# Vector-engine reordering around three phase boundaries: the out-projection to FFN step, the embedding-gate to FFN step, and the final post-norm of the last FFN

A Trainium2 kernel in raw Bass, reviewed for correctness before it was run.

## The reference

~~~python
import jax, jax.numpy as jnp
from jax import lax
import numpy as np
D_MODEL = 1024
BATCH = 1
SEQ = 256
DEPTH = 1
N_Q_HEADS = 16
N_KV_HEADS = 2
HEAD_DIM = 64
Q_PER_KV = N_Q_HEADS // N_KV_HEADS
WINDOW = 128
BLOCK = 128
ROPE_THETA = 500000.0
ROPE_DIM = HEAD_DIM // 4
ATTN_W = N_Q_HEADS * HEAD_DIM
KV_W = N_KV_HEADS * HEAD_DIM
CONV_CH = D_MODEL
CONV_WIDTH = 31
D_FF = 2816
PLE_DIM = 256
EPS = 1e-6
NEG_INF = -1e30
SPLIT_SIZES = (ATTN_W, KV_W, KV_W, 2 * CONV_CH, 2 * D_MODEL)
D_IN = sum(SPLIT_SIZES)
def rmsnorm(x, g):
    xf = x.astype(jnp.float32)
    y = xf * lax.rsqrt(jnp.mean(xf * xf, axis=-1, keepdims=True) + EPS) * g.astype(jnp.float32)
    return y.astype(x.dtype)
def layernorm(x, g, b):
    xf = x.astype(jnp.float32)
    mu = jnp.mean(xf, axis=-1, keepdims=True)
    xc = xf - mu
    var = jnp.mean(xc * xc, axis=-1, keepdims=True)
    y = xc * lax.rsqrt(var + EPS) * g.astype(jnp.float32) + b.astype(jnp.float32)
    return y.astype(x.dtype)
def swiglu(h, w_gu, w_down):
    g, u = jnp.split(h @ w_gu, 2, axis=-1)
    return (jax.nn.silu(g) * u) @ w_down
def partial_rope(t, cos, sin):
    half = ROPE_DIM // 2
    t1 = t[..., :half]
    t2 = t[..., half:ROPE_DIM]
    rot = jnp.concatenate([t1 * cos - t2 * sin, t2 * cos + t1 * sin], axis=-1)
    return jnp.concatenate([rot.astype(t.dtype), t[..., ROPE_DIM:]], axis=-1)
def rope_tables(seq):
    inv_freq = ROPE_THETA ** (-jnp.arange(0, ROPE_DIM, 2, dtype=jnp.float32) / ROPE_DIM)
    ang = jnp.arange(seq, dtype=jnp.float32)[:, None] * inv_freq[None, :]
    return jnp.cos(ang)[None, :, None, :], jnp.sin(ang)[None, :, None, :]
def sliding_window_attention(q, k, v, sinks):
    B, S = q.shape[0], q.shape[1]
    nb = S // BLOCK
    qb = q.reshape(B, nb, BLOCK, N_KV_HEADS, Q_PER_KV, HEAD_DIM)
    def band(t):
        tb = t.reshape(B, nb, BLOCK, N_KV_HEADS, HEAD_DIM)
        prev = jnp.concatenate([jnp.zeros_like(tb[:, :1]), tb[:, :-1]], axis=1)
        return jnp.concatenate([prev, tb], axis=2)
    kb, vb = band(k), band(v)
    scale = HEAD_DIM ** -0.5
    s = jnp.einsum('bnqhgd,bnkhd->bnhgqk', qb, kb,
                   preferred_element_type=jnp.float32) * scale
    qi = jnp.arange(BLOCK)[:, None]
    kj = jnp.arange(2 * BLOCK)[None, :]
    delta = qi + BLOCK - kj
    kpos = jnp.arange(nb)[:, None, None] * BLOCK + kj[None] - BLOCK
    valid = (delta >= 0) & (delta < WINDOW) & (kpos >= 0)
    s = jnp.where(valid[None, :, None, None], s, NEG_INF)
    sink = sinks.astype(jnp.float32).reshape(N_KV_HEADS, Q_PER_KV)[None, None, :, :, None, None]
    m = jnp.maximum(jnp.max(s, axis=-1, keepdims=True), sink)
    pr = jnp.exp(s - m)
    denom = jnp.sum(pr, axis=-1, keepdims=True) + jnp.exp(sink - m)
    o = jnp.einsum('bnhgqk,bnkhd->bnqhgd', pr / denom, vb.astype(jnp.float32))
    return o.reshape(B, S, ATTN_W).astype(q.dtype)
def causal_depthwise_conv(u, w_dw, b_dw):
    up = jnp.pad(u, ((0, 0), (CONV_WIDTH - 1, 0), (0, 0)))
    y = lax.conv_general_dilated(up, w_dw[:, None, :], window_strides=(1,), padding='VALID',
                                 dimension_numbers=('NWC', 'WIO', 'NWC'),
                                 feature_group_count=CONV_CH)
    return y + b_dw
def first_inputs(seed: int = 0) -> dict:
    key = jax.random.key(seed)
    ks = jax.random.split(key, 32)
    def nrm(k, shape, scale):
        return jax.random.normal(k, shape, jnp.float32) * scale
    def gain(k, shape):
        return 1.0 + 0.05 * jax.random.normal(k, shape, jnp.float32)
    L = DEPTH
    return {
        "x": nrm(ks[0], (BATCH, SEQ, D_MODEL), 1.0),
        "p": nrm(ks[1], (DEPTH, BATCH, SEQ, PLE_DIM), 1.0),
        "ffn1_norm": gain(ks[2], (L, D_MODEL)),
        "ffn1_wgu": nrm(ks[3], (L, D_MODEL, 2 * D_FF), D_MODEL ** -0.5),
        "ffn1_wdown": nrm(ks[4], (L, D_FF, D_MODEL), D_FF ** -0.5),
        "mix_norm": gain(ks[5], (L, D_MODEL)),
        "w_in": nrm(ks[6], (L, D_MODEL, D_IN), D_MODEL ** -0.5),
        "q_norm": gain(ks[7], (L, HEAD_DIM)),
        "k_norm": gain(ks[8], (L, HEAD_DIM)),
        "sinks": nrm(ks[9], (L, N_Q_HEADS), 0.5),
        "attn_proj": nrm(ks[10], (L, ATTN_W, D_MODEL), ATTN_W ** -0.5),
        "dw_w": nrm(ks[11], (L, CONV_WIDTH, CONV_CH), CONV_WIDTH ** -0.5),
        "dw_b": nrm(ks[12], (L, CONV_CH), 0.02),
        "conv_ln_g": gain(ks[13], (L, CONV_CH)),
        "conv_ln_b": nrm(ks[14], (L, CONV_CH), 0.02),
        "conv_proj": nrm(ks[15], (L, CONV_CH, D_MODEL), CONV_CH ** -0.5),
        "w_out": nrm(ks[16], (L, D_MODEL, D_MODEL), D_MODEL ** -0.5),
        "ffn2_norm": gain(ks[17], (L, D_MODEL)),
        "ffn2_wgu": nrm(ks[18], (L, D_MODEL, 2 * D_FF), D_MODEL ** -0.5),
        "ffn2_wdown": nrm(ks[19], (L, D_FF, D_MODEL), D_FF ** -0.5),
        "ple_proj": nrm(ks[20], (L, PLE_DIM, D_MODEL), PLE_DIM ** -0.5),
        "ple_norm": gain(ks[21], (L, D_MODEL)),
        "ple_gate_norm": gain(ks[22], (L, D_MODEL)),
        "ple_gate_w": nrm(ks[23], (L, D_MODEL, D_MODEL), D_MODEL ** -0.5),
    }
def first_block(x, p, ffn1_norm, ffn1_wgu, ffn1_wdown, mix_norm, w_in, q_norm, k_norm, sinks,
              attn_proj, dw_w, dw_b, conv_ln_g, conv_ln_b, conv_proj, w_out,
              ffn2_norm, ffn2_wgu, ffn2_wdown, ple_proj, ple_norm, ple_gate_norm, ple_gate_w):
    B, S = x.shape[0], x.shape[1]
    cos, sin = rope_tables(S)
    offs = np.cumsum((0,) + SPLIT_SIZES)
    for i in range(DEPTH):
        x = x + 0.5 * swiglu(rmsnorm(x, ffn1_norm[i]), ffn1_wgu[i], ffn1_wdown[i])
        h = rmsnorm(x, mix_norm[i])
        z = h @ w_in[i]
        zq, zk, zv, zc, zg = [z[..., offs[j]:offs[j + 1]] for j in range(len(SPLIT_SIZES))]
        q = rmsnorm(zq.reshape(B, S, N_Q_HEADS, HEAD_DIM), q_norm[i])
        k = rmsnorm(zk.reshape(B, S, N_KV_HEADS, HEAD_DIM), k_norm[i])
        v = zv.reshape(B, S, N_KV_HEADS, HEAD_DIM)
        q = partial_rope(q, cos, sin)
        k = partial_rope(k, cos, sin)
        a = sliding_window_attention(q, k, v, sinks[i]) @ attn_proj[i]
        ca, cb = jnp.split(zc, 2, axis=-1)
        u = ca * jax.nn.sigmoid(cb)
        u = causal_depthwise_conv(u, dw_w[i], dw_b[i])
        c = jax.nn.silu(layernorm(u, conv_ln_g[i], conv_ln_b[i])) @ conv_proj[i]
        ga, gb = jnp.split(zg, 2, axis=-1)
        merged = jax.nn.sigmoid(ga) * a + jax.nn.sigmoid(gb) * c
        x = x + merged @ w_out[i]
        x = x + 0.5 * swiglu(rmsnorm(x, ffn2_norm[i]), ffn2_wgu[i], ffn2_wdown[i])
        e = rmsnorm(p[i] @ ple_proj[i], ple_norm[i])
        gate = jax.nn.sigmoid(rmsnorm(x, ple_gate_norm[i]) @ ple_gate_w[i])
        x = x + gate * e
    return x
N_MOD = 9
GLA_HEADS = 4
GLA_DK = D_MODEL // 2
GLA_DV = D_MODEL
GLA_HK = GLA_DK // GLA_HEADS
GLA_HV = GLA_DV // GLA_HEADS
GLA_RANK = 16
GLA_TAU = 16.0
GLA_CHUNK = 64
FOX_HEADS = 16
FOX_HD = D_MODEL // FOX_HEADS
FOX_W = FOX_HEADS * FOX_HD
Q_BLOCK = 128
SPLITS = (GLA_DK, GLA_DK, GLA_DV, GLA_RANK, GLA_DV, FOX_W, FOX_W, FOX_W, FOX_HEADS, D_MODEL, D_MODEL)
IN_COLS = 2 * GLA_DK + 2 * GLA_DV + GLA_RANK + 3 * FOX_W + FOX_HEADS + 2 * D_MODEL
def rmsnorm_2(x, g):
    xf = x.astype(jnp.float32)
    y = xf * lax.rsqrt(jnp.mean(xf * xf, axis=-1, keepdims=True) + EPS)
    return (y * g.astype(jnp.float32)).astype(x.dtype)
def swiglu_2(h, w_gu, w_dn):
    g, u = jnp.split(h @ w_gu, 2, axis=-1)
    return (jax.nn.silu(g) * u) @ w_dn
def gla_chunked(q, k, v, log_a):
    B, H, T, dk = q.shape
    dv = v.shape[-1]
    C = GLA_CHUNK
    N = T // C
    def to_chunks(a):
        return a.reshape(B, H, N, C, a.shape[-1]).transpose(2, 0, 1, 3, 4)
    qc, kc, vc, gc = to_chunks(q), to_chunks(k), to_chunks(v), to_chunks(log_a)
    causal = jnp.tril(jnp.ones((C, C), dtype=bool))[:, :, None]
    def step(S, inp):
        qi, ki, vi, gi = inp
        b = jnp.cumsum(gi, axis=2)
        o_inter = jnp.einsum('bhtd,bhde->bhte', qi * jnp.exp(b), S)
        diff = b[:, :, :, None, :] - b[:, :, None, :, :]
        decay = jnp.exp(jnp.where(causal, diff, -jnp.inf))
        A = jnp.einsum('bhtd,bhsd,bhtsd->bhts', qi, ki, decay)
        o = o_inter + jnp.einsum('bhts,bhse->bhte', A, vi)
        b_last = b[:, :, -1:, :]
        S_new = jnp.exp(b_last[:, :, 0, :, None]) * S + jnp.einsum(
            'bhsd,bhse->bhde', ki * jnp.exp(b_last - b), vi)
        return S_new, o
    S0 = jnp.zeros((B, H, dk, dv), jnp.float32)
    _, o = lax.scan(step, S0, (qc, kc, vc, gc))
    return o.transpose(1, 2, 0, 3, 4).reshape(B, H, T, dv)
def fox_attention(q, k, v, logf):
    B, H, T, hd = q.shape
    F = jnp.cumsum(logf, axis=-1)
    nb = T // Q_BLOCK
    qb = q.reshape(B, H, nb, Q_BLOCK, hd).transpose(2, 0, 1, 3, 4)
    Fb = F.reshape(B, H, nb, Q_BLOCK).transpose(2, 0, 1, 3)
    kpos = jnp.arange(T)
    scale = hd ** -0.5
    def block(args):
        qi, Fi, i = args
        s = jnp.einsum('bhqd,bhkd->bhqk', qi, k).astype(jnp.float32) * scale
        s = s + Fi[..., None] - F[:, :, None, :]
        qpos = i * Q_BLOCK + jnp.arange(Q_BLOCK)
        s = jnp.where(kpos[None, :] <= qpos[:, None], s, -jnp.inf)
        p = jax.nn.softmax(s, axis=-1)
        return jnp.einsum('bhqk,bhkd->bhqd', p.astype(v.dtype), v)
    o = lax.map(block, (qb, Fb, jnp.arange(nb)))
    return o.transpose(1, 2, 0, 3, 4).reshape(B, H, T, hd)
def token_mixer(h, w_in, w_a2, b_a, b_f, g_gla, w_pa, w_pb, w_out):
    B, T, _ = h.shape
    f32 = jnp.float32
    z = h @ w_in
    cuts = np.cumsum(SPLITS)[:-1].tolist()
    q_a, k_a, v_a, a_low, r_a, q_b, k_b, v_b, f_b, gate_a, gate_b = jnp.split(z, cuts, axis=-1)
    def heads(t, n):
        return t.reshape(B, T, n, -1).transpose(0, 2, 1, 3)
    log_a = jax.nn.log_sigmoid((a_low @ w_a2 + b_a).astype(f32)) / GLA_TAU
    o_a = gla_chunked(heads(q_a.astype(f32) * (GLA_HK ** -0.5), GLA_HEADS),
                      heads(k_a.astype(f32), GLA_HEADS),
                      heads(v_a.astype(f32), GLA_HEADS),
                      heads(log_a, GLA_HEADS))
    o_a = rmsnorm_2(o_a.transpose(0, 2, 1, 3), g_gla.reshape(GLA_HEADS, GLA_HV))
    o_a = o_a.astype(h.dtype).reshape(B, T, GLA_DV) * jax.nn.silu(r_a)
    logf = jax.nn.log_sigmoid((f_b + b_f).astype(f32)).transpose(0, 2, 1)
    o_b = fox_attention(heads(q_b, FOX_HEADS), heads(k_b, FOX_HEADS), heads(v_b, FOX_HEADS), logf)
    o_b = o_b.transpose(0, 2, 1, 3).reshape(B, T, FOX_W)
    merged = jax.nn.sigmoid(gate_a) * (o_a @ w_pa) + jax.nn.sigmoid(gate_b) * (o_b @ w_pb)
    return merged @ w_out
def second_inputs(seed: int = 0) -> dict:
    key = jax.random.key(seed)
    ks = jax.random.split(key, 20)
    L, D = DEPTH, D_MODEL
    nrm = jax.random.normal
    def w(k, shape, fan_in):
        return nrm(k, shape, jnp.float32) * fan_in ** -0.5
    return {
        "x": nrm(ks[0], (BATCH, SEQ, D), jnp.float32),
        "c": nrm(ks[1], (BATCH, D), jnp.float32),
        "w_ada": w(ks[2], (L, D, N_MOD * D), D) * 0.5,
        "b_ada": 0.02 * nrm(ks[3], (L, N_MOD * D), jnp.float32),
        "g_pre": 1.0 + 0.05 * nrm(ks[4], (L, 3, D), jnp.float32),
        "g_post": 1.0 + 0.05 * nrm(ks[5], (L, 3, D), jnp.float32),
        "w_gu1": w(ks[6], (L, D, 2 * D_FF), D),
        "w_dn1": w(ks[7], (L, D_FF, D), D_FF),
        "w_gu2": w(ks[8], (L, D, 2 * D_FF), D),
        "w_dn2": w(ks[9], (L, D_FF, D), D_FF),
        "w_in": w(ks[10], (L, D, IN_COLS), D),
        "w_a2": w(ks[11], (L, GLA_RANK, GLA_DK), GLA_RANK),
        "b_a": 0.1 * nrm(ks[12], (L, GLA_DK), jnp.float32),
        "b_f": 1.0 + 0.1 * nrm(ks[13], (L, FOX_HEADS), jnp.float32),
        "g_gla": 1.0 + 0.05 * nrm(ks[14], (L, GLA_DV), jnp.float32),
        "w_pa": w(ks[15], (L, GLA_DV, D), GLA_DV),
        "w_pb": w(ks[16], (L, FOX_W, D), FOX_W),
        "w_out": w(ks[17], (L, D, D), D),
    }
def second_block(x, c, w_ada, b_ada, g_pre, g_post, w_gu1, w_dn1, w_gu2, w_dn2,
              w_in, w_a2, b_a, b_f, g_gla, w_pa, w_pb, w_out):
    B = x.shape[0]
    for l in range(DEPTH):
        mods = (jax.nn.silu(c) @ w_ada[l] + b_ada[l]).reshape(B, N_MOD, 1, D_MODEL)
        sh1, sc1, gt1, sh2, sc2, gt2, sh3, sc3, gt3 = [mods[:, i] for i in range(N_MOD)]
        h = rmsnorm_2(x, g_pre[l, 0]) * (1 + sc1) + sh1
        x = x + 0.5 * gt1 * rmsnorm_2(swiglu_2(h, w_gu1[l], w_dn1[l]), g_post[l, 0])
        h = rmsnorm_2(x, g_pre[l, 1]) * (1 + sc2) + sh2
        y = token_mixer(h, w_in[l], w_a2[l], b_a[l], b_f[l], g_gla[l], w_pa[l], w_pb[l], w_out[l])
        x = x + gt2 * rmsnorm_2(y, g_post[l, 1])
        h = rmsnorm_2(x, g_pre[l, 2]) * (1 + sc3) + sh3
        x = x + 0.5 * gt3 * rmsnorm_2(swiglu_2(h, w_gu2[l], w_dn2[l]), g_post[l, 2])
    return x
def setup_inputs(seed=0):
    out = dict(first_inputs(seed))
    for name, value in second_inputs(seed + 1).items():
        if name != "x":
            out[name + "_2"] = value
    return out
def reference(
    x, p, ffn1_norm, ffn1_wgu, ffn1_wdown, mix_norm, w_in, q_norm, k_norm, sinks, attn_proj,
    dw_w, dw_b, conv_ln_g, conv_ln_b, conv_proj, w_out, ffn2_norm, ffn2_wgu, ffn2_wdown,
    ple_proj, ple_norm, ple_gate_norm, ple_gate_w, c_2, w_ada_2, b_ada_2, g_pre_2, g_post_2,
    w_gu1_2, w_dn1_2, w_gu2_2, w_dn2_2, w_in_2, w_a2_2, b_a_2, b_f_2, g_gla_2, w_pa_2, w_pb_2,
    w_out_2,
):
    x = first_block(
        x, p, ffn1_norm, ffn1_wgu, ffn1_wdown, mix_norm, w_in, q_norm, k_norm, sinks, attn_proj,
        dw_w, dw_b, conv_ln_g, conv_ln_b, conv_proj, w_out, ffn2_norm, ffn2_wgu, ffn2_wdown,
        ple_proj, ple_norm, ple_gate_norm, ple_gate_w,
    )
    return second_block(
        x, c_2, w_ada_2, b_ada_2, g_pre_2, g_post_2, w_gu1_2, w_dn1_2, w_gu2_2, w_dn2_2, w_in_2,
        w_a2_2, b_a_2, b_f_2, g_gla_2, w_pa_2, w_pb_2, w_out_2,
    )
_drawn_inputs = setup_inputs
def setup_inputs(seed=0):
    import zlib
    import numpy as np
    out = dict(_drawn_inputs(seed))
    spreads = {}
    factors = {'mix_norm': 2.753,
     'q_norm': 8.0,
     'k_norm': 8.0,
     'sinks': 32.934,
     'dw_b': 4.133,
     'conv_ln_g': 3.019,
     'conv_ln_b': 8.0,
     'ffn2_norm': 3.12,
     'ple_gate_norm': 42.515,
     'g_post_2': 12.546,
     'b_a_2': 6.257,
     'b_f_2': 64.0,
     'g_gla_2': 29.6,
     'ple_norm': 6.191,
     'w_pb_2': 4.959}
    for name, (base, spread) in spreads.items():
        noise = np.random.default_rng([zlib.crc32(name.encode()), seed]).standard_normal(out[name].shape)
        drawn = base * np.exp(spread * noise) if base else spread * noise
        out[name] = __import__('jax').numpy.asarray(drawn.astype(out[name].dtype))
    for name, factor in factors.items():
        out[name] = (out[name] * factor).astype(out[name].dtype)
    return out
~~~

## The kernel before

This version passed the check below.

Parts that the change does not touch are left out, as marked.

~~~python
from contextlib import ExitStack
import concourse.bass as bass
from concourse import mybir
F32 = mybir.dt.float32
F32R = mybir.dt.float32r
BF16 = mybir.dt.bfloat16
I32 = mybir.dt.int32
ALU = mybir.AluOpType
ACT = mybir.ActivationFunctionType
AX = mybir.AxisListType.X
P = 128
S = 256
T = S // P
D = 1024
KC = D // P
FF = 2816
FC = FF // P
HALF = 256
UPB = FF // HALF
UNIT = 1024
RING = 8
LEAD = 2
EPS = 1e-6
NEG = -1e30
TAPS = 31
NH = 16
HD = 64
GH = 4
GDK = 128
GDV = 256
LEVELS = [64, 32, 16, 8, 4, 2, 1]
AUG = HD + 2
ROWS = ([("conv_ln_g", 0), ("conv_ln_b", 0),
        ("mix_norm", 0), ("ffn2_norm", 0), ("ple_gate_norm", 0), ("g_pre_2", 0), ("g_pre_2", 1), ("g_pre_2", 2),
        ("c_2", 0)] + [("b_ada_2", m) for m in (0, 1, 3, 4, 6, 7)])
ROW = {}
for _i, (_n, _k) in enumerate(ROWS):
    ROW[(_n, _k)] = _i
NROW = len(ROWS)
C_ID, C_ONES, C_TRI, C_W, C_Z, C_D, C_COS, C_SIN, C_SUM, C_GLA = 0, 128, 256, 384, 512, 640, 768, 784, 800, 928
NGLA = 1 + len(LEVELS)
NCONST = C_GLA + NGLA * P
NF = S + 32
NPAIR = 15
M3 = 64
NFT = 2 * P + M3
C_FT = NCONST
C_FW = C_FT + T * NFT
C_FI = C_FW + NFT
NTABLE = C_FI + 3 * S
# ... lines 51 to 96 left out
def two_blocks(nc, A, consts, out):
    ctx = ExitStack()
    with ctx:
# ... lines 100 to 175 left out
        ARENA = at[0] + (RAW0 - at[0]) % 256
        hid_hi, _, e = place("hid_hi", [P, FC, S], F32R, ARENA)
        hid_lo, _, e = place("hid_lo", [P, FC, S], F32R, e)
        HB = e
        h, _, _ = place("h", [P, T, D], F32, HB)
# ... lines 181 to 244 left out
        ps = ctx.enter_context(nc.psum_tensor("ps", [P, 8, 512], F32))
# ... lines 246 to 255 left out
        def sem(name):
            if name not in sems:
                sems[name] = ctx.enter_context(nc.semaphore(name))
            return sems[name]
        units = []
        MIX = [("qkv", 0), ("qkv", 1), ("qkv", 2), ("conv", 0), ("conv", 1), ("conv", 2), ("conv", 3)]
        MIX += [("gate", i) for i in range(4)]
        MIX_AT = {b: p for p, b in enumerate(MIX)}
        NMIX = 4 * len(MIX)
# ... lines 265 to 280 left out
        def ffn_units(wgu, wdn):
            up = [cols_units(wgu, j * HALF, 2 * HALF, FF + j * HALF) for j in range(UPB)]
            return up[0], row_units(wdn)
        ffn = [None] * 4
        ffn[0] = ffn_units(A["ffn1_wgu"][0], A["ffn1_wdown"][0])
        w_in = A["w_in"][0]
        CA, CB, ZG = 1280, 2304, 3328
# ... lines 288 to 296 left out
        u_cp = row_units(A["conv_proj"][0])
        u_wo = row_units(A["w_out"][0])
        ffn[1] = ffn_units(A["ffn2_wgu"][0], A["ffn2_wdown"][0])
        u_pp = row_units(A["ple_proj"][0])
        u_pg = row_units(A["ple_gate_w"][0])
        ffn[2] = ffn_units(A["w_gu1_2"][0], A["w_dn1_2"][0])
        w_in2 = A["w_in_2"][0]
        M2 = len(units)
# ... lines 305 to 315 left out
        u_wo2 = row_units(A["w_out_2"][0])
        ffn[3] = ffn_units(A["w_gu2_2"][0], A["w_dn2_2"][0])
        NU = len(units)
        count = [0] * RING
# ... lines 320 to 332 left out
        NORM = {"f0": 0, "mix": 1, "f1": 2, "gate": 3, "f2": 4, "mix2": 5, "f3": 6}
        TURN = {"f0": 0, "mix": 1, "att": 2, "merge": 3, "f1": 4, "gate": 5, "f2": 6, "mix2": 7, "oa": 8, "att2": 9, "merge2": 10, "f3": 11}
        ONE_ROW = ["conv_ln_g", "conv_ln_b", "mix_norm", "ffn2_norm", "ple_gate_norm", "c_2"]
        MADE = {"merge": 0, "f2": 1, "mix2": 2, "oa": 3, "merge2": 4, "f3": 5}
        FOLDED = ["f0", "mix", "f1", "gate"]
        SCALE_ROW = {"mix": ("mix_norm", 0), "f1": ("ffn2_norm", 0), "gate": ("ple_gate_norm", 0)}
# ... lines 339 to 343 left out
        MODS = {"f2": 0, "mix2": 1, "f3": 2}
        FFN = ["f0", "f1", "f2", "f3"]
        ROOTS = ["f2_1", "f2_post0", "mix2_0", "f2_post1", "mix2_1", "gla",
                 "mix2_post0", "f3_0", "mix2_post1", "f3_1", "f3_post0", "f3_post1"]
        XQ = 4
        XW = D // XQ
        POST = {"emb": 0, "f2": 1, "mix2": 2, "f3": 3}
        SKEW = 4
        FIRST_TILE = {"f0": 1, "merge": 2, "wo": 3, "f1": 4, "emb": 5, "f2": 7, "merge2": 9, "mix2": 11, "f3": 13}
        def pss_at(key, t, half=1):
            return {"f2": 2, "mix2": 6}[key] + 2 * t + half + 1 if key != "f3" else 10 + t + 1
        def ss_at(key, t, half=1):
            if key == "f2":
                return 9 + half if t == 0 else 11
            return {"mix2": 11, "f3": 15}[key] + 2 * t + half + 1
        def group(key):
            return 4 if key in ("merge", "gate", "merge2") else 2
# ... lines 361 to 364 left out
        LN_BANKS = [6, 7, 4, 5]
        A0 = NMIX - 13
        SPLIT_AT = {0: 0, 1: 1, 2: 2, 7: 3}
        PROD_AT = [22, A0 + 1]
        INV_AT = [28, A0 + 7]
        ADA_F = 24
        MOD_AT = {}
        for f in range(3):
            MOD_AT.update({(f"f{f}", 7): (3 * f,), (f"f{f}", UPB): (3 * f + 1,), (f"f{f}", UPB + 1): (3 * f + 2,)})
        ADA_AT = [0, 0, 0, 2, 4, 5, 7, 8, 10, 12, 14, 16]
        TURN_BANKS = [4, 6, 5, 7]
        ATT_BANKS = [4, 5, 4, 5]
        OA_BANKS = [6, 7, 6, 7]
        A2, OA_AT = 3, 4
        K_BANK, Q_BANKS = 5, [4, 5, 4, 5]
        NSTEP = 2 + len(LEVELS)
# ... lines 381 to 383 left out
        GROUPS = [(0, 4 * i, 4, 1) for i in range(4)] + [(1, 2 * i, 2, 2) for i in range(8)]
        NG = len(GROUPS)
# ... lines 386 to 430 left out
        def _(pool):
# ... lines 432 to 478 left out
            pool.dma_start(fi[:, :, :], consts[:, C_FI:NTABLE].rearrange("p (k n) -> p k n", k=3)).then_inc(sem("inverse_landed"), 16)
            pool.wait_ge(used, ffn[0][1] + FC)
            pool.memset(wraw[:, :], 0.0).then_inc(sem("wraw_cleared"), 1)
            pool.wait_ge(sem("wraw_cleared"), 1)
# ... lines 483 to 491 left out
            load_brow(1)
            pool.wait_ge(used, u_wo)
            pool.dma_start(pin[:, :, :], A["p"][0, 0].rearrange("(t p) d -> p t d", p=P)).then_inc(sem("pin_landed"), 16)
            load_ada(ADA_F + 3, ADA_F + 9)
            pool.dma_start(grow[:, :], A["ple_norm"][0].partition_broadcast(P)).then_inc(sem("grow_landed"), 16)
            load_ada(ADA_F + 9, 2 * ADA_F + 3)
            load_brow(2)
            tile_hi("f2")
            load_ada(2 * ADA_F + 3, 3 * ADA_F)
            tile_hi("mix2")
# ... lines 502 to 508 left out
            pool.dma_start(kb[HD:HD + 1, :, :], Frow[:, 1, :]).then_inc(sem("F_landed"), 16)
            tile_hi("f3")
        @block.scalar
        def _(act):
# ... lines 513 to 578 left out
            def turned_hi(key, hi=a_hi, units_between=False, cs=range(KC)):
                k = TURN[key]
                for c in cs:
# ... lines 582 to 590 left out
                    i.then_inc(sem("act_hi"), 1)
            def folded_tiles(key, ahead=0):
                tile_hi(key, 0)
                w.to(ahead)
                norm_tile(key, 0)
                norm_tile(key, 1)
                tile_hi(key, 1)
            def post_and_norm(prev, key, end):
                done, biases = FIRST_TILE[prev], 4 * (POST[prev] - 1)
                act.wait_ge(sem("first_tile"), done - 1)
                post_squares(0, 0)
                act.wait_ge(sem("first_tile"), done)
                post_squares(0, 1)
                act.wait_ge(sem("pss_ready"), pss_at(prev, 0))
# ... lines 605 to 608 left out
                biased_root(f"{key}_0", ss, 0, 2, biases + 2)
                act.wait_ge(sem("first_tile"), done + 1)
                post_squares(1, 0)
                act.wait_ge(used, end)
# ... lines 613 to 621 left out
            def ffn_part(f):
                up, dn = ffn[f]
                for j in range(UPB):
                    w.to(up + 4 * j + 6)
# ... lines 626 to 645 left out
                if f < 3:
                    act.wait_ge(sem("brow_used"), f + 1)
                    act.activation(m_hi[:, :], acc_m[:, (3 * f + 2) % 2, :], ACT.Copy).then_inc(sem("gate_hi"), 1)
                w.to(dn + FC + (1 if f == 2 else 2))
            def hidden_hi(f, j):
                act.wait_ge(sem("hid_turned"), f * UPB + j + 1)
                act.activation(hid_hi[:, 2 * j:2 * j + 2, :].rearrange("p c n -> p (c n)"), ps[:, 4 + j % 2, :], ACT.Copy)\
                   .then_inc(sem("hid_hi_ready"), 1)
            def weigh2(i):
                n, h0, nh, nk = GROUPS[i]
                L = nk * P
# ... lines 657 to 713 left out
            def weigh(i):
                n, h0, nh, nk = GROUPS[i]
                L = nk * P
# ... lines 717 to 745 left out
            ffn_part(0)
            folded_tiles("mix")
            act.wait_ge(sem("eps_ready"), 1)
            for slot in range(NMIX):
# ... lines 750 to 820 left out
            load_table(ACT.Silu)
            w.to(u_wo + 2)
            tile_hi("merge", 0)
            tile_hi("merge", 1)
            w.to(u_wo + KC + 2)
            folded_tiles("f1")
            ffn_part(1)
            act.wait_ge(sem("pin_turned"), 1)
            act.activation(b_hi[:, 0:2, :].rearrange("p c n -> p (c n)"), ps[:, 4, :], ACT.Copy).then_inc(sem("pin_hi"), 1)
            folded_tiles("gate", ahead=u_pg + 2)
            w.to(u_pg + 6)
            for t in range(T):
# ... lines 833 to 835 left out
            w.to(u_pg + KC)
            act.wait_ge(sem("first_tile"), FIRST_TILE["emb"])
            for n in range(2):
                c = slice(512 * n, 512 * (n + 1))
# ... lines 840 to 848 left out
            act.activation(h[:, 1, :], behind(1), ACT.Sigmoid, scale=rstd[:, 1:2]).then_inc(sem("gate_ready"), 1)
            tile_hi("f2", 0)
            load_table(ACT.Sqrt)
            norm_tile("f2", 1)
            norm_root("f2", 1)
            load_table(ACT.Silu)
            tile_hi("f2", 1)
            ffn_part(2)
            post_and_norm("f2", "mix2", ffn[2][1] + FC)
            def between(b):
                if b == 2:
# ... lines 860 to 918 left out
            G = u_mix2[13]
# ... lines 920 to 947 left out
            w.to(u_wo2 + KC + 1)
            post_and_norm("mix2", "f3", u_wo2 + KC)
            load_table(ACT.Silu)
            ffn_part(3)
            act.wait_ge(sem("first_tile"), FIRST_TILE["f3"])
            post_tile("f3", 0)
            act.wait_ge(sem("first_tile"), FIRST_TILE["f3"] + 1)
            act.activation(junk[:, 0:512], acc(1, 0), ACT.Square, accum_out=half_ss[:, 0:1]).then_inc(sem("ss_ready"), 1)
            act.wait_ge(used, ffn[3][1] + FC)
            act.activation(junk[:, 512:], acc(1, 1), ACT.Square, accum_out=pss[:, 1:2]).then_inc(sem("pss_ready"), 1)
            act.wait_ge(sem("pss_ready"), pss_at("f3", 1))
            act.wait_ge(sem("emb_ready"), T + 1)
            act.activation(rt[:, 1, 1:2], pss[:, 1:2], ACT.Sqrt, scale=0.25 / D, bias=half_ss[:, 1:2]).then_inc(sem("sqrt_ready"), 1)
        @block.vector
        def _(dve):
# ... lines 963 to 1025 left out
            def tile_root(key, t):
                c = slice(t, t + 1)
                dve.wait_ge(sem("ss_ready"), ss_at(key, t))
                inverse_root(f"{key}_{t}", rstd[:, c], ss[:, c], 1.0 / D, [rt[:, 0, c], rt[:, 1, c]],
                             root_bias[:, 2 + t:3 + t] if NORM[key] >= 5 else None)
            def tile_lo(key, t, c0=0, c1=KC):
                n = group(key)
                for c in range(c0, c1, n):
# ... lines 1034 to 1044 left out
            def chunk_lo(key, t, c):
# ... lines 1046 to 1050 left out
                dve.tensor_tensor(dst, shift[:, c, :], hf.bitcast(F32), ALU.subtract).then_inc(sem("first_lo" if c == 0 else "act_lo"), 1)
            def gated(key, t, n):
                c = slice(512 * n, 512 * (n + 1))
                dve.tensor_tensor(h[:, t, c], acc(t, n), GT[:, MODS[key], c], ALU.mult).then_inc(sem("post_made"), 1)
            def post_root(key, t):
                c = slice(t, t + 1)
                dve.wait_ge(sem("pss_ready"), pss_at(key, t))
                inverse_root(f"{key}_post{t}", prs[:, c], pss[:, c], 1.0 / D, [rt[:, 0, c], rt[:, 1, c]],
                             root_bias[:, c] if key != "f3" else None)
            def post_sum(key, t, n):
                c = slice(512 * n, 512 * (n + 1))
                dve.wait_ge(sem("post_made"), 4 * (POST[key] - 1) + 2 * t + n + 1)
                dve.scalar_tensor_tensor(x[:, t, c], h[:, t, c], prs[:, t:t + 1], x[:, t, c], ALU.mult, ALU.add).then_inc(sem("x_ready"), 1)
            def post_and_norm(prev, key, end):
                biases = 4 * (POST[prev] - 1)
                dve.wait_ge(sem("pss_ready"), pss_at(prev, 0, 0))
                half_bias(0, biases + 1)
                gated(prev, 0, 0)
                dve.wait_ge(sem("pss_ready"), pss_at(prev, 0))
                gated(prev, 0, 1)
                post_root(prev, 0)
                post_sum(prev, 0, 0)
# ... lines 1073 to 1080 left out
                half_bias(1, biases + 3)
                gated(prev, 1, 0)
                dve.wait_ge(sem("pss_ready"), pss_at(prev, 1))
                gated(prev, 1, 1)
                chunk_lo(key, 0, 0)
                post_root(prev, 1)
                chunk_lo(key, 0, 1)
                tile_lo(key, 0, 2, 4)
                post_sum(prev, 1, 0)
                tile_lo(key, 0, 4, 6)
                post_sum(prev, 1, 1)
                tile_lo(key, 0, 6)
                dve.wait_ge(sem("ss_ready"), ss_at(key, 1, 0))
                half_bias(3, biases + 4)
# ... lines 1095 to 1099 left out
                chunk_lo(key, 1, 1)
                tile_lo(key, 1, 2)
            def row_scales(key):
                q = NORM[key]
                dve.wait_ge(sem("ss_ready"), 2 * q + 2)
                rsqrt(rstd[:, :], ss[:, :], 1.0 / D, small(rt), sem("rstd_ready"), q + 1)
            def add_to_x(key, factor, t, end=None):
                if t == 0:
                    dve.wait_ge(sem("first_tile"), FIRST_TILE[key])
                else:
                    dve.wait_ge(used, end)
                for n in range(2):
                    c = slice(512 * n, 512 * (n + 1))
                    dve.scalar_tensor_tensor(x[:, t, c], acc(t, n), factor, x[:, t, c], ALU.mult, ALU.add).then_inc(sem("x_ready"), 1)
            def folded_tiles(prev, key, factor, end, ahead=0):
                add_to_x(prev, factor, 0)
                tile_lo(key, 0, 0, 4)
                add_to_x(prev, factor, 1, end)
                tile_lo(key, 0, 4)
                w.to(ahead)
                tile_lo(key, 1)
                row_scales(key)
            def turned_lo(key, hi=a_hi, lo=a_lo, units_between=False, cs=range(KC)):
# ... lines 1123 to 1134 left out
            def ffn_part(f):
                up, dn = ffn[f]
                for j in range(UPB):
                    w.to(up + 4 * j + 6)
# ... lines 1139 to 1176 left out
                take_mods(FFN[f], UPB + 1)
                w.to(dn + FC + (1 if f == 2 else 2))
            def hidden_lo(f, j):
                dve.wait_ge(sem("hid_hi_ready"), f * UPB + j + 1)
# ... lines 1181 to 1228 left out
            def heaviest2(i):
                n, h0, nh, nk = GROUPS[i]
                L = nk * P
# ... lines 1232 to 1245 left out
            def heaviest(i):
                n, h0, nh, nk = GROUPS[i]
                L = nk * P
# ... lines 1249 to 1325 left out
            def merge(buf, done, key, end):
                for t in range(T):
                    if t == 0:
                        dve.wait_ge(sem("first_tile"), FIRST_TILE[key])
                    else:
                        dve.wait_ge(used, end)
                    for n in range(2):
# ... lines 1333 to 1335 left out
                        dve.tensor_tensor(buf[:, t, a], buf[:, t, a], buf[:, t, b], ALU.add).then_inc(sem("h_ready"), 1)
                    tile_lo(key, 0, 4 * t, 4 * t + 4)
                tile_lo(key, 1)
            for m in (identb, maskD):
                dve.memset(m[:, :], 1.0).then_inc(sem("mask_ready"), 1)
# ... lines 1341 to 1347 left out
            ffn_part(0)
            folded_tiles("f0", "mix", 0.5, ffn[0][1] + FC)
            dve.wait_ge(sem("small_landed"), 128)
            for r in (0, HD):
# ... lines 1352 to 1393 left out
                        dve.wait_ge(sem("u_hi_ready"), j - 1)
                    ins = dve.scalar_tensor_tensor(cub[:, j % 2, t, :], acc(t, p % 2)[:, 0:HALF], rstd[:, t:t + 1],
                                                   csg[:, j % 2, t, :], ALU.mult, ALU.mult)
                ins.then_inc(sem("cub_ready"), 1)
            for slot in range(NMIX):
                p, i = slot // 4, slot % 4
                a = slot - A0
                if 0 <= a < NG:
                    heaviest(a)
                if i == 0 and p > 0 and MIX[p - 1][0] == "conv":
                    gated_conv(p - 1)
                if slot == A0 - 3:
                    dve.wait_ge(sem("k_turned"), 1)
                    dve.wait_ge(sem("kTz_cleared"), 1)
                    for g in range(2):
                        for half in range(2):
                            r = slice(half * HD, (half + 1) * HD)
                            dve.tensor_copy(kTz[r, g, half, :], ps[r, K_BANK, g * S:(g + 1) * S]).then_inc(sem("kT_ready"), 1)
                w.to(M1 + slot + 4)
                if 1 <= a <= NG:
                    take_values(a - 1)
                if slot in SPLIT_AT:
                    split_lo(SPLIT_AT[slot])
                if i == 1 and p > 0 and MIX[p - 1][0] == "conv":
                    conv_lo(MIX[p - 1][1])
                if slot in (5, 9):
                    sum_heads(slot // 4 - 1)
                if Q1 <= slot < Q1 + 6:
                    shape_heads(slot - Q1)
                if i == 1:
                    take_mods("mix", p)
                for n in range(2):
                    if PROD_AT[n] <= slot < PROD_AT[n] + 4:
                        spectrum_products(n, slot - PROD_AT[n])
                    if PROD_AT[n] + 3 <= slot < PROD_AT[n] + 6:
                        product_lo(n, slot - PROD_AT[n] - 3)
                if slot == INV_AT[1] + 3:
                    conv_mean()
            conv_root()
            turned_lo("att")
            conv_norm()
            for k in range(KC):
                w.to(u_ap + k + 4)
                if k >= 4:
                    c = 2 * k - 8
                    dve.wait_ge(sem("b_hi_ready"), k - 3)
                    for k in range(c, c + 2):
                        dve.tensor_tensor(b_lo[:, k, :], cf[:, k, :], b_hi[:, k, :].bitcast(F32), ALU.subtract).then_inc(sem("b_ready"), 1)
            w.to(u_cp + 4)
            dve.wait_ge(used, u_cp)
            dve.wait_ge(sem("gates_ready"), 2 * T)
            for t in range(T):
                gate_product(gates, 0, "gated_a", t)
            w.to(u_wo + 2)
            merge(gates, "gated_b", "merge", u_wo)
            w.to(u_wo + KC + 2)
            folded_tiles("wo", "f1", 1.0, u_wo + KC)
            ffn_part(1)
            dve.wait_ge(sem("pin_hi"), 1)
            dve.tensor_tensor(b_lo[:, 0:2, :].rearrange("p c n -> p (c n)"), ps[:, 4, :],
                              b_hi[:, 0:2, :].rearrange("p c n -> p (c n)").bitcast(F32), ALU.subtract).then_inc(sem("pin_lo"), 1)
            folded_tiles("f1", "gate", 0.5, ffn[1][1] + FC, ahead=u_pg + 2)
            w.to(u_pg + 6)
            dve.wait_ge(sem("pss_ready"), 2)
            dve.wait_ge(sem("grow_landed"), 16)
            rsqrt(prs[:, :], pss[:, :], 1.0 / D, small(rt))
            for t in range(T):
                dve.scalar_tensor_tensor(emb[:, t, :], wide(t), prs[:, t:t + 1], grow[:, :], ALU.mult, ALU.mult).then_inc(sem("emb_ready"), 1)
            w.to(u_pg + KC)
            dve.wait_ge(sem("emb_ready"), T)
            def gate_emb(t):
                dve.wait_ge(sem("gate_ready"), t + 2)
                then(dve.tensor_tensor(h[:, t, :], h[:, t, :], emb[:, t, :], ALU.mult))
            def emb_sum(t, n):
                c = slice(512 * n, 512 * (n + 1))
                dve.tensor_tensor(x[:, t, c], x[:, t, c], h[:, t, c], ALU.add).then_inc(sem("x_ready"), 1)
            for n in range(2):
                c = slice(512 * n, 512 * (n + 1))
                dve.wait_ge(sem("gate_ready"), n + 1)
                then(dve.tensor_tensor(h[:, 0, c], h[:, 0, c], emb[:, 0, c], ALU.mult))
                dve.tensor_tensor(x[:, 0, c], x[:, 0, c], h[:, 0, c], ALU.add).then_inc(sem("x_ready"), 1)
            dve.wait_ge(sem("ss_ready"), ss_at("f2", 0, 0))
            then(dve.tensor_scalar(root_bias[:, 2:3], first_half[:, 2:3], 1.0 / D, EPS, ALU.mult, ALU.add))
            w.to(u_pg + KC + 1)
            dve.wait_ge(sem("ss_ready"), ss_at("f2", 0))
            then(dve.scalar_tensor_tensor(rt[:, 0, 0:1], ss[:, 0:1], 1.0 / D, root_bias[:, 2:3], ALU.mult, ALU.add))
            factor = row_root(rstd[:, 0:1], rt[:, 0, 0:1], rt[:, 1, 0:1])
            dve.wait_ge(sem("x_ready"), 14)
            scaled_turn("f2", factor)
            gate_emb(1)
            chunk_lo("f2", 0, 0)
            chunk_lo("f2", 0, 1)
            emb_sum(1, 0)
            tile_lo("f2", 0, 2, 4)
            emb_sum(1, 1)
            w.to(u_pg + KC + 2)
            tile_lo("f2", 0, 4)
            tile_root("f2", 1)
            dve.wait_ge(sem("x_ready"), 16)
            normalise("f2", 1)
            chunk_lo("f2", 1, 0)
            chunk_lo("f2", 1, 1)
            tile_lo("f2", 1, 2)
            ffn_part(2)
            post_and_norm("f2", "mix2", ffn[2][1] + FC)
            qf, kf, bf = (b_[:, :, :].rearrange("p h n -> p (h n)") for b_ in (qa, ka, bc))
            def masked(i):
                dve.wait_ge(sem("gla_scores"), i + 1)
                if i == NSTEP - 1:
                    dve.tensor_copy(AT[:, 2, :, :].rearrange("p h n -> p (h n)"), ps[:, 4, :]).then_inc(sem("gla_masked"), 1)
                    return
                m = glam[:, i, :].unsqueeze(1).to_broadcast([P, GH, P])
                tmp = gtmp[:, :].rearrange("p (h n) -> p h n", n=P)
                for tile in range(T):
                    src = ps[:, 4 + tile, :].rearrange("p (h n) -> p h n", n=P)
                    if i == 0:
                        ins = dve.tensor_tensor(AT[:, tile, :, :], src, m, ALU.mult)
                    else:
                        then(dve.tensor_tensor(tmp, src, m, ALU.mult))
                        ins = dve.tensor_tensor(AT[:, tile, :, :], AT[:, tile, :, :], tmp, ALU.add)
                    if tile == T - 1:
                        ins.then_inc(sem("gla_masked"), 1)
                        dve.wait_ge(sem("gla_masked"), i + 1)
                    else:
                        then(ins)
            def blocks(a, L, side):
                return a.rearrange("p (b s l) -> p b s l", s=2, l=L)[:, :, side, :]
            def level(i):
                L = (LEVELS + [P])[i - 1]
                return L, [dd[:, s, :].rearrange("p (b l) -> p b l", l=L) for s in range(2)]
            def differences(i):
                L, d = level(i)
                n = GH * S // (2 * L)
                last = bf.rearrange("p (b s l) -> p b s l", s=2, l=L)[:, :, 0, L - 1:L].to_broadcast([P, n, L])
                then(dve.tensor_tensor(d[0], blocks(bf, L, 1), last, ALU.subtract))
                dve.tensor_tensor(d[1], last, blocks(bf, L, 0), ALU.subtract).then_inc(sem("diff_ready"), 1)
            def decayed(i):
                L, d = level(i)
                dve.wait_ge(sem("decay_ready"), i)
                then(dve.tensor_tensor(blocks(qd[:, :], L, 1), blocks(qf, L, 1), d[0], ALU.mult))
                dve.tensor_tensor(blocks(kd[:, :], L, 0), blocks(kf, L, 0), d[1], ALU.mult).then_inc(sem("decayed"), 1)
            w.to(M2 + 4)
            for b in BLOCKS2:
                u1 = after2(b)
                if b >= 5:
                    masked(b - 5)
                    differences(b - 4)
                w.to(u1 + 2)
                if b == 2:
                    dve.wait_ge(sem("f_turned"), 1)
                    f = ps[:, 6, 0:32 * T].rearrange("p (t n) -> p t n", n=32)[:, :, 16:32]
                    then(dve.tensor_tensor(lf[:, 0, :, :], f, bfb[:, :].unsqueeze(1).to_broadcast([P, T, NH]), ALU.add))
# ... lines 1546 to 1567 left out
                    then(dve.memset(qd[:, :], 0.0))
                    then(dve.memset(kd[:, :], 0.0))
                if b >= 5:
                    decayed(b - 4)
                w.to(u1 + 4)
                if 7 <= b <= 10:
                    dve.wait_ge(used, u1)
                    for pair in range(2):
                        src = acc(pair, b % 2)[HD:P, :].rearrange("p (h n) -> p h n", n=S)
                        dve.tensor_scalar(heads_of(b, pair, 1), src, HD ** -0.5 if b < 9 else 1.0, None, ALU.mult).then_inc(sem("qkb_dve"), 1)
            masked(NSTEP - 1)
            w.to(u_mix2[13] + 5)
            dve.wait_ge(sem("gla_squares"), T * GH)
            inverse_root("gla", ga_ss[:, 1, :], ga_ss[:, 0, :], 1.0 / GDV, [ga_ss[:, 2, :], ga_ss[:, 3, :]])
            for t in range(T):
                for q in range(GH):
                    c = slice(q * GDV, (q + 1) * GDV)
                    i = dve.scalar_tensor_tensor(va[:, t, c], ps[:, 4 + 2 * t + q // 2, (q % 2) * GDV:(q % 2 + 1) * GDV],
                                                 ga_ss[:, 1, t * GH + q:t * GH + q + 1], ggla[:, c], ALU.mult, ALU.mult)
                i.then_inc(sem("gla_taken"), 1)
            dve.wait_ge(sem("gla_taken"), T)
            def gate_gla(n):
                for t in range(T):
                    c = slice(512 * n, 512 * (n + 1))
                    dve.tensor_tensor(va[:, t, c], va[:, t, c], ra[:, t, c], ALU.mult).then_inc(sem("h_ready"), 1)
            gate_gla(0)
            G = u_mix2[13]
            for step in range(16):
                a = step - A2
                if step in (OA_AT + 1, OA_AT + 2):
                    turned_lo("oa", b_hi, b_lo, cs=range(4 * (step - OA_AT - 1), 4 * (step - OA_AT)))
                if 0 <= a < NG:
                    heaviest2(a)
                if step == A2:
                    gate_gla(1)
                w.to(G + step + 4)
                if 1 <= a <= NG:
                    take_values2(a - 1)
            turned_lo("att2")
            w.to(u_pb + 4)
            dve.wait_ge(sem("gates2_ready"), 2 * T)
            dve.wait_ge(used, u_pb)
            for t in range(T):
                gate_product(gates2, 0, "gated2_a", t)
            w.to(u_wo2 + 2)
            merge(gates2, "gated2_b", "merge2", u_wo2)
            w.to(u_wo2 + KC + 1)
            post_and_norm("mix2", "f3", u_wo2 + KC)
            ffn_part(3)
            dve.wait_ge(sem("pss_ready"), pss_at("f3", 0))
            gated("f3", 0, 0)
            gated("f3", 0, 1)
            post_root("f3", 0)
            post_sum("f3", 0, 0)
            post_sum("f3", 0, 1)
            dve.wait_ge(sem("ss_ready"), ss_at("f3", 1) + 1)
            dve.tensor_scalar(half_ss[:, 1:2], half_ss[:, 0:1], 0.25 / D, 0.25 * EPS, ALU.mult, ALU.add).then_inc(sem("emb_ready"), 1)
            gated("f3", 1, 0)
            dve.wait_ge(sem("pss_ready"), pss_at("f3", 1))
            gated("f3", 1, 1)
            a, v, r = rt[:, 1, 1:2], rt[:, 0, 1:2], prs[:, 1:2]
            dve.wait_ge(sem("emb_ready"), T + 1)
            then(dve.scalar_tensor_tensor(v, pss[:, 1:2], 0.25 / D, half_ss[:, 1:2], ALU.mult, ALU.add))
            dve.wait_ge(sem("sqrt_ready"), ROOTS.index("f3_post1") + 1)
            then(dve.reciprocal(r, a))
            then(dve.scalar_tensor_tensor(a, v, r, a, ALU.mult, ALU.add))
            then(dve.reciprocal(r, a))
            post_sum("f3", 1, 0)
            post_sum("f3", 1, 1)
        @block.tensor
        def _(pe):
            def slot(u, buf, kk, n, c0=0, c1=None):
                a = buf[:, u % RING, kk * n:(kk + 1) * n]
                return a[:, c0:c1 if c1 is not None else n]
            def col_unit(u, k0, dst, hi=a_hi, lo=a_lo, midway=None, chunks_of=None):
                _, nk, n = units[u]
                pe.wait_ge(lo_ready, u + 1)
                for kk in range(nk):
                    kc = k0 + kk
                    if chunks_of is not None:
                        act_ready(chunks_of, kc)
                    if kk == 1 and midway is not None:
                        midway()
                    for t in range(T):
                        a = [v[:, kc, t * P:(t + 1) * P] for v in (hi, lo)]
                        pe.matmul(dst(t)[:, 0:n], a[0], slot(u, w_hi, kk, n), start=kc == 0, stop=False)
                        pe.matmul(dst(t)[:, 0:n], a[0], slot(u, w_lo, kk, n), start=False, stop=False)
                        i = pe.matmul(dst(t)[:, 0:n], a[1], slot(u, w_hi, kk, n), start=False, stop=kc == KC - 1)
                i.then_inc(used, 1)
            def standing_unit(u, k0, banks_of):
                _, nk, n = units[u]
                pe.wait_ge(lo_ready, u + 1)
                for kk in range(nk):
                    kc = k0 + kk
                    for q in range(n // P):
                        dst = banks_of[q // 2][:, (q % 2) * S:(q % 2 + 1) * S]
                        hi, lo = (slot(u, w_, kk, n, q * P, (q + 1) * P) for w_ in (w_hi, w_lo))
                        pe.matmul(dst, hi, a_hi[:, kc, :], start=kc == 0 and q % 2 == 0, stop=False, skip_group_check=True)
                        pe.matmul(dst, lo, a_hi[:, kc, :], start=False, stop=False, skip_group_check=True)
                        i = pe.matmul(dst, hi, a_lo[:, kc, :], start=False, stop=kc == KC - 1, skip_group_check=True)
                i.then_inc(used, 1)
            def narrow_unit(u):
                pe.wait_ge(lo_ready, u + 1)
                dst = ps[0:32, 7, 0:S]
                for c in range(KC):
                    hi, lo = (slot(u, w_, c, 32) for w_ in (w_hi, w_lo))
                    pe.matmul(dst, hi, a_hi[:, c, :], start=c == 0, stop=False)
                    pe.matmul(dst, lo, a_hi[:, c, :], start=False, stop=False)
                    i = pe.matmul(dst, hi, a_lo[:, c, :], start=False, stop=c == KC - 1)
                i.then_inc(used, 1)
            def row_half(u, kc, t, last, hi, lo, bank):
                a = [v[:, kc, t * P:(t + 1) * P] for v in (hi, lo)]
                for x_, w_ in ((0, w_hi), (0, w_lo), (1, w_hi)):
                    for n in range(2):
                        i = pe.matmul(ps[:, bank + 2 * t + n, :], a[x_], slot(u, w_, 0, D, 512 * n, 512 * (n + 1)),
# ... lines 1683 to 1694 left out
            def last_halves(u0, n, hi, lo):
                for t in range(T):
                    for half in range(2):
# ... lines 1698 to 1703 left out
                        if t == 0 or half == 0:
                            i.then_inc(sem("first_tile"), 1)
            def last_rows(u0, n, hi, lo, bank=0, late=None, halves=False):
                for k in range(n - SKEW, n):
                    pe.wait_ge(lo_ready, u0 + k + 1)
                    i = row_half(u0 + k, k, 0, n - 1, hi, lo, bank)
                i.then_inc(sem("first_tile"), 1)
                if halves:
                    for k in range(n - SKEW, n - 2):
                        row_half(u0 + k, k, 1, n - 1, hi, lo, bank).then_inc(used, 1)
                    for half in range(2):
# ... lines 1715 to 1718 left out
                        if half == 0:
                            i.then_inc(sem("first_tile"), 1)
                    return
                for k in range(n - SKEW, n):
# ... lines 1723 to 1790 left out
            def ffn_part(f, late=None):
                up, dn = ffn[f]
                for j in range(UPB):
                    if j >= 2:
# ... lines 1795 to 1798 left out
                    for i in range(4):
# ... lines 1800 to 1809 left out
                        if i == 3:
                            sum_mods(FFN[f], j)
                for k in range(FC - SKEW):
                    if k == 2:
                        turn_hidden(f, UPB - 1)
# ... lines 1815 to 1822 left out
                    if k < 2:
                        if k == 0:
                            first_down(f, dn)
                        continue
                    row_unit(dn + k, k, FC - 1, hid_hi, hid_lo)
                    if k == 4:
                        sum_mods(FFN[f], UPB)
# ... lines 1830 to 1832 left out
                if f == 2:
                    last_halves(dn, FC, hid_hi, hid_lo)
                else:
                    last_rows(dn, FC, hid_hi, hid_lo, late=late, halves=f == 3)
            def first_down(f, u):
                for n in (1, 0):
# ... lines 1839 to 1875 left out
            def score_heads2(i):
                n, h0, nh, nk = GROUPS[i]
                L = nk * P
# ... lines 1879 to 1908 left out
            def score_heads(i):
                n, h0, nh, nk = GROUPS[i]
                L = nk * P
# ... lines 1912 to 2080 left out
            pe.wait_ge(sem("gated_a"), 2)
            first_rows(u_wo, "merge", gates, KC, a_hi, a_lo)
            tile_ready("merge", 1, KC - 1)
            last_rows(u_wo, KC, a_hi, a_lo, late=lambda part: turn_tile("f1", x, 0, 4 * part, 4 * part + 4))
            def turn_gate(part):
                pe.wait_ge(sem("mod_taken"), 6)
# ... lines 2087 to 2101 left out
            pe.wait_ge(sem("gate_ready"), T + 1)
            turn_tile("f2", h, 0)
            ffn_part(2)
            pe.wait_ge(sem("mod_taken"), 9)
# ... lines 2106 to 2184 left out
            G = u_mix2[13]
# ... lines 2186 to 2220 left out
            busy(4, 7)
            turn_tile("f3", h, 0)
            ffn_part(3)
_INS = ["x", "p", "ffn1_norm", "ffn1_wgu", "ffn1_wdown", "mix_norm", "w_in", "q_norm", "k_norm", "sinks", "attn_proj",
# ... lines 2225 to 2228 left out
def kernel(**inputs):
# ... lines 2230 to 2235 left out
    for name in _INS:
        a = _np.ascontiguousarray(inputs[name])
        arrays[f"in_{name}_dram"] = a
        args[name] = nc.dram_tensor(f"in_{name}_dram", a.shape, _mybir.dt.from_np(a.dtype), kind="ExternalInput").ap()
    table = shape_constants()
    arrays["shape_constants_dram"] = table
    consts = nc.dram_tensor("shape_constants_dram", table.shape, _mybir.dt.float32, kind="ExternalInput").ap()
    out = nc.dram_tensor("out_0_dram", (1, S, D), _mybir.dt.float32, kind="ExternalOutput").ap()
# ... lines 2244 to 2247 left out
~~~

## The change

The change shortens the Vector engine's critical path at three hand-overs. At the first two, the low-part split of one later weight unit moves behind activation work that the Tensor engine needs sooner (`ahead=u_wo + KC + 2`, and `tile_lo("f2", 0, 4)` before `w.to(u_pg + KC + 2)`). At the end of the last FFN, the gate products of tile 1 start as soon as the Tensor engine has finished each half, using `first_tile` and `used`. Each no longer waits for ScalarE's sum of squares of its own half, which is only needed for the root that follows.

~~~diff
--- before.py
+++ after.py
@@ -1445,10 +1445,10 @@
             for t in range(T):
                 gate_product(gates, 0, "gated_a", t)
             w.to(u_wo + 2)
             merge(gates, "gated_b", "merge", u_wo)
-            w.to(u_wo + KC + 2)
-            folded_tiles("wo", "f1", 1.0, u_wo + KC)
+            w.to(u_wo + KC + 1)
+            folded_tiles("wo", "f1", 1.0, u_wo + KC, ahead=u_wo + KC + 2)
             ffn_part(1)
             dve.wait_ge(sem("pin_hi"), 1)
             dve.tensor_tensor(b_lo[:, 0:2, :].rearrange("p c n -> p (c n)"), ps[:, 4, :],
                               b_hi[:, 0:2, :].rearrange("p c n -> p (c n)").bitcast(F32), ALU.subtract).then_inc(sem("pin_lo"), 1)
@@ -1485,10 +1485,10 @@
             chunk_lo("f2", 0, 1)
             emb_sum(1, 0)
             tile_lo("f2", 0, 2, 4)
             emb_sum(1, 1)
+            tile_lo("f2", 0, 4)
             w.to(u_pg + KC + 2)
-            tile_lo("f2", 0, 4)
             tile_root("f2", 1)
             dve.wait_ge(sem("x_ready"), 16)
             normalise("f2", 1)
             chunk_lo("f2", 1, 0)
@@ -1619,13 +1619,15 @@
             gated("f3", 0, 1)
             post_root("f3", 0)
             post_sum("f3", 0, 0)
             post_sum("f3", 0, 1)
+            dve.wait_ge(sem("first_tile"), FIRST_TILE["f3"] + 1)
+            gated("f3", 1, 0)
             dve.wait_ge(sem("ss_ready"), ss_at("f3", 1) + 1)
             dve.tensor_scalar(half_ss[:, 1:2], half_ss[:, 0:1], 0.25 / D, 0.25 * EPS, ALU.mult, ALU.add).then_inc(sem("emb_ready"), 1)
-            gated("f3", 1, 0)
+            dve.wait_ge(used, ffn[3][1] + FC)
+            gated("f3", 1, 1)
             dve.wait_ge(sem("pss_ready"), pss_at("f3", 1))
-            gated("f3", 1, 1)
             a, v, r = rt[:, 1, 1:2], rt[:, 0, 1:2], prs[:, 1:2]
             dve.wait_ge(sem("emb_ready"), T + 1)
             then(dve.scalar_tensor_tensor(v, pss[:, 1:2], 0.25 / D, half_ss[:, 1:2], ALU.mult, ALU.add))
             dve.wait_ge(sem("sqrt_ready"), ROOTS.index("f3_post1") + 1)
~~~

## The check

The check is the build for the chip, then a run in the instruction-level simulator with its race detector on. The run must end, and the outputs must be finite and agree with the reference within bounds. The ways it can end:

A. it passes
B. a data race: two accesses to the same memory (SBUF, PSUM or DRAM) that nothing orders, a PSUM bank conflict among them
C. a semaphore race: a wait that different increments can meet, or an increment or clear that is not ordered with a wait and can change what the wait sees
D. deadlock or hang: instructions wait on each other for ever, whether the build finds the cycle, the simulator stops, or the run times out
E. NaN or inf turns up in an output or on the way
F. wrong values: finite, but they differ from the reference by more than the check allows
G. a read of memory that was never written or still holds another tile's data, or an access out of bounds
H. the build refuses the kernel: no space, an operand or instruction that the hardware rules do not allow, or a check of the builder such as low-precision accumulation
I. the chip stops the program with an error

## The review, before the run

**Final post-norm of f3 (riskiest).** In the old code DVE ran `gated("f3", 1, 0)` after `ss_ready` reached `ss_at("f3", 1) + 1`. It ran `gated("f3", 1, 1)` after `pss_ready` reached `pss_at("f3", 1)` = 12. ScalarE raises both from its Square passes over `acc(1, 0)` and `acc(1, 1)`, so the old waits ordered DVE after PE and also after ScalarE.

The new waits are `first_tile >= FIRST_TILE["f3"] + 1` = 14 and `used >= ffn[3][1] + FC`. These are the same conditions ScalarE waits on before those two Squares.

- PE to DVE order is sound. `last_rows(..., halves=True)` raises `first_tile` to 13 after tile 0 and to 14 after half 0 of tile 1. `used` reaches its end with half 1.
- ScalarE to DVE order is gone. `act.activation(junk[:, 0:512], acc(1, 0), ACT.Square, ...)` and DVE's `tensor_tensor(h[:, t, c], acc(t, n), GT..., ALU.mult)` both read all 128 partitions of one 512-column PSUM bank. Nothing orders the two. The same holds for `acc(1, 1)`.
- By rough timing each read lasts about 0.6 µs. If DVE has finished tile 0's `post_sum` calls by then, both engines are released by the same increment.

The bytes are only read, so this is not a value hazard. The Trainium skill's PSUM page, however, counts ScalarE-read against VectorE-read in one bank and quadrant as a collision.

The rest of the visible code respects this rule. `post_and_norm` waits for `pss_ready` before each half's `gated`. `hidden_lo` waits for `hid_hi_ready`, and the pin split waits for `pin_hi`. DVE's share of the `qkb` heads reads only `[HD:P, :]`, which leaves the other quadrants free. The two new reads are the only place seen that gives the rule up.

**Other f3 state.**
- `post_made` increments keep their order, so `post_sum("f3", 1, 0)` still waits for 4·2+2+0+1 = 11. Safe.
- `GT[:, 2, :]` was already read for tile 0. Safe.
- `half_ss[:, 0:1]` is still read after its `ss_ready` wait, and `pss[:, 1:2]` after `pss_ready` 12. Safe.
- `h[:, 1, :]` was last read by PE before the matmuls that raise `first_tile` to 14. Safe unless the hidden placement makes `junk` alias it, which is unlikely because norms use `junk` while `h` is live.

**wo to f1.** `w.to(u_wo + KC + 1)` leaves one unit for `ahead`.
- Unit `u_wo+11` needs its ring slot back from unit `u_wo+3`. DVE has by then passed `used >= u_wo + KC` in `add_to_x(..., 1, end)`, so the slot is free.
- ScalarE makes that unit's high part in `w.to(u_wo + KC + 2)`, before its own `folded_tiles("f1")`. A raw buffer for that unit can depend only on earlier low splits, which are done.
- PE first needs that unit in FFN 1, after the f1 turns. No cycle.
- `a_lo` of tile 0 is protected by `first_tile` 3, and tile 1 by `used`. Neither moved.

**gate to f2.** `tile_lo("f2", 0, 4)` now precedes one weight split.
- It waits for the high parts of chunks 4 to 7. These come from the tile-0 turn, which PE starts after `gate_ready` 3 and the scaled identity, and not from unit `u_pg+11`.
- Reuse of `a_lo` is covered by `gate_ready`, and chunks 2 and 3 were already written at this point.
- `act_lo` and `lo_ready` are separate counters, and each keeps its own order.

**Numerics, shapes, build.** Operands, dtypes and arithmetic are unchanged, with no new buffer and no new instruction form.

**Least trust:** the two early `gated("f3", 1, n)` calls, which share a bank with ScalarE's Square without any order. The doubt is whether the race detector treats two reads of a bank as a conflict. The consistent serialisation elsewhere suggests that it does.

A 0.33, B 0.59, C 0.02, D 0.03, E 0.005, F 0.01, G 0.005, H 0.005, I 0.005

Forecast: B.

## The result

The version failed with a data race.

~~~text
PsumBankConflict: PSUM bank conflict (core 0): Activation READ(ps) and the earlier DVE READ(ps) both use PSUM bank 2, partitions 0-31, and nothing orders them: the earlier instruction is DVE instruction #1326 and engine Activation is only synchronized with DVE instructions through #1317. Two engines may not access one 2048-byte PSUM bank within the same 32-partition quadrant at the same time, reads included and whether or not their bytes overlap (here partitions 0-127 on DVE and 0-127 on Activation): the bank is one single-ported RAM per partition and the hardware does not arbitrate. On trn2 the NEFF runs to completion and NRT reports TRAINIUM_NC_ERROR_TYPE_PSUM_COLLISION (NRT_EXEC_COMPLETED_WITH_ERR, code 1004), a colliding read can return corrupted data and a colliding Activation or DVE write is mostly dropped; measured for every pairing of a PE write, an Activation read or write and a DVE read or write in one block, clean across quadrants and across banks. Order the two with a semaphore wait, or put them on different banks. (neuron-cc's scheduler fences such pairs, in a pass concourse does not run; Tile serializes the accesses to each PSUM bank.)
Prior Instruction I-6266 : DVE TensorTensor wait:S[first_tile]>=14 out=[dt.float32@h_111_set+1024:[[2048, 128], [1, 512]]] in=[dt.float32@ps_set+1024:[[4096, 128], [1, 512]], dt.float32@GT_59_set+2048:[[3072, 128], [1, 512]]] op=AluOpType.mult  update:S[post_made]++1
Current Instruction I-3498 : ACT Activation wait:S[first_tile]>=14 out=[dt.float32@junk_90_set:[[1024, 128], [1, 512]], dt.float32@half_ss_85_set:[[2, 128], [1, 1]]] in=[dt.float32@ps_set+1024:[[4096, 128], [1, 512]], 0, 1, 0] func=ActivationFunctionType.Square  update:S[ss_ready]++1
~~~

## The repair

A later version passed the same check. Against the failing version:

~~~diff
--- before.py
+++ after.py
@@ -1614,25 +1614,23 @@
             w.to(u_wo2 + KC + 1)
             post_and_norm("mix2", "f3", u_wo2 + KC)
             ffn_part(3)
             dve.wait_ge(sem("pss_ready"), pss_at("f3", 0))
             gated("f3", 0, 0)
             gated("f3", 0, 1)
             post_root("f3", 0)
             post_sum("f3", 0, 0)
             post_sum("f3", 0, 1)
-            dve.wait_ge(sem("first_tile"), FIRST_TILE["f3"] + 1)
-            gated("f3", 1, 0)
             dve.wait_ge(sem("ss_ready"), ss_at("f3", 1) + 1)
             dve.tensor_scalar(half_ss[:, 1:2], half_ss[:, 0:1], 0.25 / D, 0.25 * EPS, ALU.mult, ALU.add).then_inc(sem("emb_ready"), 1)
-            dve.wait_ge(used, ffn[3][1] + FC)
+            gated("f3", 1, 0)
+            dve.wait_ge(sem("pss_ready"), pss_at("f3", 1))
             gated("f3", 1, 1)
-            dve.wait_ge(sem("pss_ready"), pss_at("f3", 1))
             a, v, r = rt[:, 1, 1:2], rt[:, 0, 1:2], prs[:, 1:2]
             dve.wait_ge(sem("emb_ready"), T + 1)
             then(dve.scalar_tensor_tensor(v, pss[:, 1:2], 0.25 / D, half_ss[:, 1:2], ALU.mult, ALU.add))
             dve.wait_ge(sem("sqrt_ready"), ROOTS.index("f3_post1") + 1)
             then(dve.reciprocal(r, a))
             then(dve.scalar_tensor_tensor(a, v, r, a, ALU.mult, ALU.add))
             then(dve.reciprocal(r, a))
             post_sum("f3", 1, 0)
             post_sum("f3", 1, 1)
~~~

## Why

**The fault.** On ScalarE, the end of the kernel waits for the first half of tile 1 and squares it:

`act.wait_ge(sem("first_tile"), FIRST_TILE["f3"] + 1)`
`act.activation(junk[:, 0:512], acc(1, 0), ACT.Square, accum_out=half_ss[:, 0:1]).then_inc(sem("ss_ready"), 1)`

The change makes DVE wait for the same count and then read the same bank:

`dve.wait_ge(sem("first_tile"), FIRST_TILE["f3"] + 1)`
`gated("f3", 1, 0)`

`FIRST_TILE["f3"]` is 13, so both engines wait for 14. The tool prints `wait:S[first_tile]>=14` on both instructions. Both read `ps_set+1024`, which at 512 fp32 per bank is the start of bank 2. Both cover partitions 0 to 127 and 512 columns.

PE raises `first_tile`. That orders each reader after PE, but it does not order the readers against each other. The tool finds Activation synchronized with DVE only through #1317, while the DVE read is #1326.

Before the change, DVE ran this product only after `dve.wait_ge(sem("ss_ready"), ss_at("f3", 1) + 1)`. That value is 15 + 2 + 1 + 1 + 1 = 20, and the Square itself raises `ss_ready`. So DVE read the bank after ScalarE had finished with it. The change moved the product in front of that wait.

The second half has the same defect. `gated("f3", 1, 1)` moved in front of the `pss_ready` wait for 10 + 1 + 1 = 12, behind `dve.wait_ge(used, ffn[3][1] + FC)`. ScalarE's Square of `acc(1, 1)` waits for that same `used` count. The `ss_ready` wait between the two products covers only the first Square. The report stops at bank 2, so a conflict on the second bank comes from reading the code and was not run on its own.

**The repair.** Two placements cure it.
- `gated("f3", 1, 0)` again stands after the `ss_ready` wait, so it follows the Square of `acc(1, 0)`.
- `dve.wait_ge(sem("pss_ready"), pss_at("f3", 1))` again stands before `gated("f3", 1, 1)`, so it follows the Square of `acc(1, 1)`.

This is a cure and not a silenced check: each DVE read now waits on the increment attached to the ScalarE instruction that reads the same bank. It gives up the overlap that the change added.

The two deleted DVE waits, on `first_tile` and on `used`, are not what removes the conflict. They become redundant, because ScalarE's Squares already wait for those counts. The `tensor_scalar` on `half_ss` still follows its own `ss_ready` wait in every version.

The lines of this block are now as they were in the version that passed before the change. The other two hunks, `ahead=u_wo + KC + 2` and the earlier `tile_lo("f2", 0, 4)`, remain in the repaired version, which passed. They have nothing to do with the failure.

**Not settled.** No run shows whether restoring the order only for bank 2 would have exposed the conflict on the second half. No timing of either version is shown.

## On a chip

Yes, if the two reads overlap: the Trainium skill's PSUM page measured overlapping ScalarE and VectorE reads of one bank and quadrant raising PSUM_COLLISION on every execute, with status 1004 and mostly wrong data for the readers. Wrong data here could reach tile 1's sum of squares and its gated product, and so its output rows. The shared `first_tile` count makes an overlap possible, but no chip run of this kernel is shown.

## The review in hindsight

The forecast was right. The step that decided it was checking who else waits for the new condition: "These are the same conditions ScalarE waits on before those two Squares." From there it concluded that order with PE remained and order with ScalarE was gone. It named `acc(1, 0)`, the bank the tool reported, and also `acc(1, 1)`.

Two flaws are real. The review says "The bytes are only read, so this is not a value hazard." The PSUM page says the opposite: colliding readers mostly get wrong data, so an overlap can change values on the chip.

It also left 0.33 on a pass because of a doubt "whether the race detector treats two reads of a bank as a conflict." The PSUM page counts reads against reads, and letter B names a PSUM bank conflict, so the doubt deserved less weight. The order in the old code, where every `gated` call of f3 followed the matching `ss_ready` or `pss_ready` wait, pointed the same way, and the review itself cites the same serialisation elsewhere.

## What to carry to other kernels

When a wait on one consumer is replaced by a wait on the producer, list every other engine that reads or writes the same PSUM bank and find what now orders it against the moved instruction. Two engines released by the same producer count are, by that count, ordered after the producer and not against each other. In PSUM a pair of reads by two engines needs an order between them, or different banks or quadrants, because a bank is not arbitrated even when nothing is written.
